# A change to a kernel

A Trainium2 kernel in Tile. Each change is traced through the code before it is run; then its result is given, and at the end why.

## The inputs

From the reference program:

~~~python
D_MODEL = 1024
BATCH = 1
SEQ = 256
DEPTH = 2
N_HEADS = 16
HEAD_DIM = D_MODEL // N_HEADS
N_KV_GROUPS = 4
HEADS_PER_GROUP = N_HEADS // N_KV_GROUPS
N_BRANCH = 3
CMP_LEN = 32
CMP_STRIDE = 16
CMP_HIDDEN = 4 * HEAD_DIM
SLC_LEN = 64
SLC_TOP_N = 16
WINDOW = 512
Q_BLOCK = 64
D_FF = 2816
CONV_WIDTH = 3
RMS_EPS = 1e-6
NEG_INF = -1e30
FORCE_SCORE = 1e30
kernel_name = "yoco_shortconv_nsa_macaron_trunk"
_drawn_inputs = setup_inputs
def setup_inputs(seed: int = 0) -> dict:
    key = jax.random.key(seed)
    ks = jax.random.split(key, 20)
    f32 = jnp.float32
    D = D_MODEL
    n_a = DEPTH // 2
    n_b = DEPTH - n_a
    kv_cols = N_BRANCH * 2 * N_KV_GROUPS * HEAD_DIM
    def dense(k, shape, fan_in):
        return jax.random.normal(k, shape, f32) * fan_in ** -0.5
    def small(k, shape, s):
        return jax.random.normal(k, shape, f32) * s
    return {
        "x": jax.random.normal(ks[0], (BATCH, SEQ, D), f32),
        "c": jax.random.normal(ks[1], (BATCH, D), f32),
        "ada_w": dense(ks[2], (DEPTH, D, 9 * D), D),
        "ada_b": small(ks[3], (DEPTH, 9 * D), 0.01),
        "norm_g": 1.0 + small(ks[4], (DEPTH, 3, 2, D), 0.05),
        "ffn_w_in": dense(ks[5], (DEPTH, 2, D, 2 * D_FF), D),
        "ffn_w_out": dense(ks[6], (DEPTH, 2, D_FF, D), D_FF),
        "a_w_in": dense(ks[7], (n_a, D, 3 * D), D),
        "a_conv": dense(ks[8], (n_a, CONV_WIDTH, D), CONV_WIDTH),
        "a_w_out": dense(ks[9], (n_a, D, D), D),
        "kv_norm_g": 1.0 + small(ks[10], (D,), 0.05),
        "kv_ada_w": dense(ks[11], (D, 2 * D), D),
        "kv_ada_b": small(ks[12], (2 * D,), 0.01),
        "kv_w": dense(ks[13], (D, kv_cols), D),
        "cmp_pos": small(ks[14], (2, CMP_LEN, HEAD_DIM), 0.1),
        "cmp_w1": dense(ks[15], (2, CMP_LEN * HEAD_DIM, CMP_HIDDEN), CMP_LEN * HEAD_DIM),
        "cmp_w2": dense(ks[16], (2, CMP_HIDDEN, HEAD_DIM), CMP_HIDDEN),
        "b_w_in": dense(ks[17], (n_b, D, N_HEADS * HEAD_DIM + N_BRANCH * N_HEADS), D),
        "b_w_out": dense(ks[18], (n_b, N_HEADS * HEAD_DIM, D), N_HEADS * HEAD_DIM),
    }
def setup_inputs(seed=0):
    import zlib
    import numpy as np
    out = dict(_drawn_inputs(seed))
    spreads = {}
    factors = {'ada_b': 2.838, 'kv_norm_g': 3.079, 'kv_ada_b': 8.0, 'cmp_pos': 9.158}
    for name, (base, spread) in spreads.items():
        noise = np.random.default_rng([zlib.crc32(name.encode()), seed]).standard_normal(out[name].shape)
        drawn = base * np.exp(spread * noise) if base else spread * noise
        out[name] = jnp.asarray(drawn.astype(out[name].dtype))
    for name, factor in factors.items():
        out[name] = (out[name] * factor).astype(out[name].dtype)
    return out
~~~

## The kernel

This version passes the check below. Parts that the changes do not touch are left out, as marked.

~~~python
from contextlib import ExitStack
import numpy as np
import concourse.bass as bass
import concourse.tile as tile
from concourse import mybir
from concourse._compat import with_exitstack
F32 = mybir.dt.float32
F32R = mybir.dt.float32r
AF = mybir.ActivationFunctionType
OP = mybir.AluOpType
AX = mybir.AxisListType
D = 1024
S = 256
KC = 8
FC = 22
NH = 16
EPS = 1e-6
ADA = [(1, 0, 2), (4, 3, 5), (7, 6, 8), (19, 18, None), (10, 9, 11), (13, 12, 14), (16, 15, 17)]
# ... lines 19 to 25 stand in the diff
    G_HEAD = 0.8
    def __init__(self, ctx, tc, aps):
        self.tc, self.nc, self.a = tc, tc.nc, aps
        self.const = ctx.enter_context(tc.tile_pool(name="const", bufs=1))
        self.wp = ctx.enter_context(tc.tile_pool(name="wp", bufs=1))
# ... lines 31 to 43 stand in the diff
        return self.pool
# ... lines 45 to 98 stand in the diff
        self.n_dma = self.n_spl = 0
    def w_dma(self, upto):
        while self.n_dma < min(upto, len(self.plan)):
            src, keys, _, n = self.plan[self.n_dma]
            t = self.wp.tile([128, 2048], F32, name="raw", bufs=self.RAW)
            w = n * max(len(keys), 1)
            self.nc.sync.dma_start(t[:, :w], src)
            self.raw[self.n_dma] = t
            self.n_dma += 1
    def fwd(self, n, g=0.0):
# ... lines 109 to 121 left out
        for i, last, hi, lo, raw in todo:
# ... lines 123 to 152 left out
    def g_dma(self, upto):
        while self.n_gd < min(upto, len(self.g_order)):
            t = self.gp.tile([128, D], F32, name="graw", bufs=self.GEM)
            self.nc.sync.dma_start(t, self.a["ada"][self.n_gd])
            self.g_raw[self.n_gd] = t
            self.n_gd += 1
# ... lines 159 to 191 left out
    def pump(self, rate):
        self.credit += rate
        while self.credit >= 1:
            self.g_step()
            self.credit -= 1
    def bank(self, name="in"):
        return self.ps.tile([128, 512], F32, name=name, bufs=2)
    def mm3(self, out, xh, xl, wh, wl, start, stop):
        mm = self.nc.tensor.matmul
# ... lines 201 to 210 stand in the diff
                self.mm3(o, self.hx[:, k, 0, ts], self.hx[:, k, 1, ts], wh[:, sl], wl[:, sl], k == 0, k == KC - 1)
# ... lines 212 to 228 stand in the diff
        o = self.bank("tr")
        for i in range(n):
            self.nc.tensor.transpose(o[:, i * 128:i * 128 + 128], src[:, i * 128:i * 128 + 128], self.ident)
        return o[:, :n * 128].rearrange("p (n t) -> p n t", n=n)
    def hilo(self, h, src):
        self.nc.scalar.activation(h[0], src, AF.Copy)
        self.nc.vector.tensor_sub(h[1], src, h[0].bitcast(F32))
    def row_of(self, m):
        self.g_need(m)
        for c in range(2):
            o = self.bank("tr")
            for i in range(4):
                self.nc.tensor.transpose(o[:, i * 128:i * 128 + 128],
                                         self.mod[:, m, 4 * c + i:4 * c + i + 1].to_broadcast([128, 128]), self.ident)
            self.nc.scalar.activation(self.G[:, c * 512:c * 512 + 512], o, AF.Copy)
    def squares(self, src, name, c):
        nc = self.nc
# ... lines 246 to 252 stand in the diff
            add(s[:, 2:3], s[:, 0:1], self.eps)
            return None
# ... lines 255 to 320 stand in the diff
        return self.pool.tile([128, 2, 2, S], F32R, name="H", bufs=4)
    def evac_in(self, o):
        nc = self.nc
        sg = self.tmp.tile([128, 256], F32, name="sg")
        ht = self.tmp.tile([128, 256], F32, name="ht", bufs=4)
        nc.scalar.activation(sg, o[:, 0:256], AF.Silu)
        nc.vector.tensor_mul(ht, o[:, 256:512], sg)
        return ht
    def turn_in(self, ht, H, t):
        ts = slice(t * 128, t * 128 + 128)
        o = self.turned(ht, 2)
# ... lines 332 to 392 stand in the diff
            if p < 2:
                cs = self.tmp.tile([128, 256], F32, name="sg")
# ... lines 395 to 404 stand in the diff
                    if t:
                        for i in range(2):
                            k = 4 * q + 2 * p + i
                            y = y1[:, k, :]
                            nc.vector.tensor_scalar(y, v[:, i, 2:], self.cw[:, 2, k:k + 1], None, op0=OP.mult)
                            nc.vector.scalar_tensor_tensor(y, v[:, i, 1:1 + S], self.cw[:, 1, k:k + 1], y,
# ... lines 411 to 456 stand in the diff
        for u in range(2):
            wh, wl = self.unit(*name, u)
            for k in range(4 * u, 4 * u + 4):
                for c in range(2):
                    sl = slice((k % 4 * 2 + c) * 128, (k % 4 * 2 + c) * 128 + 128)
                    hh, hl = self.hx[:, k, 0, :], self.hx[:, k, 1, :]
# ... lines 463 to 533 stand in the diff
            for j in range(8):
                jj = i * 8 + j
# ... lines 536 to 544 stand in the diff
        for e in range(2):
            o = self.bank("tr")[:, :120].rearrange("p (i n) -> p i n", i=2)
            for i in range(2):
                nc.tensor.transpose(o[:, i, :], self.hid[e][:60, i * 128:i * 128 + 128], self.ident[:60, :60])
            t = self.pool.tile([128, 2, 60], F32, name="hT", bufs=2)
            nc.vector.tensor_copy(t, o)
            self.hT.append(t)
    def cmp_keys(self):
        nc = self.nc
        kp = self.bank("tr")[:, :60]
# ... lines 555 to 570 left out
    def cmp_values(self):
        nc = self.nc
        vp = self.bank("tr")[:, :128].rearrange("p (a d) -> p a d", a=2)
        for a in range(2):
            for i in range(2):
                nc.tensor.matmul(vp[:, a, :], self.rep[a][:, i].rearrange("p c n -> p (c n)"), self.w2[:, i, 128:192],
                                 start=a == 0 and i == 0, stop=a == 1 and i == 1, skip_group_check=True)
        for a in range(2):
            nc.vector.tensor_mul(self.BD[:, 4 * a:4 * a + 4].rearrange("p c (h d) -> p (c h) d", h=2),
                                 vp[:, a, None, :].to_broadcast([128, 8, 64]),
                                 self.rmask[:, :, None].to_broadcast([128, 8, 64]))
    def att_pool(self):
        nc = self.nc
# ... lines 584 to 601 stand in the diff
        wh, wl = self.unit("q1", i - 2, u)
        for k in range(4 * u, 4 * u + 4):
            for c in range(2):
                sl = slice((k % 4 * 2 + c) * 128, (k % 4 * 2 + c) * 128 + 128)
                self.mm3(self.qo[:, c, :], wh[:, sl], wl[:, sl], self.hx[:, k, 0, :], self.hx[:, k, 1, :],
# ... lines 607 to 622 left out
        nc.scalar.activation(gv, o, AF.Exp, scale=-1.0)
# ... lines 624 to 653 left out
        self.cp = sf
# ... lines 655 to 658 left out
    def heads(self):
# ... lines 660 to 662 left out
        zb = self.Z.rearrange("p k t -> p (k t)")
        st = {}
# ... lines 665 to 673 stand in the diff
            for br in range(2):
                mm(s0[:, br, :], self.Q[p, c, 0:128], self.KT[p, br, c // 4, 0:128], start=br == 0, stop=br == 1,
                   skip_group_check=True)
            st[i] = (s0, s1)
        p3 = ap.tile([128, 512], F32, name="p3")
        self.small = ap.tile([128, 3, S], F32, name="small")
        def p_of(i):
            if i % 4 < 2:
                p = zb[:, i % 4 * 768:i % 4 * 768 + 768]
                p0, p1 = p[:, 512:], p[:, :512]
            else:
                p0 = self.small[:, i % 2, :]
# ... lines 686 to 749 left out
        done = fin = None
        for i in range(NH):
# ... lines 752 to 771 left out
            if i and i % 2 == 0:
                done = pv(i // 2 - 1)
# ... lines 774 to 777 left out
            if i < 4 or 8 <= i < 10:
                self.fwd(1)
            if i > 3:
                self.pump(self.G_HEAD)
# ... lines 782 to 829 stand in the diff
        self.Z = c.tile([128, 2, D], F32, name="z")
        self.hx = c.tile([128, KC, 2, S], F32R, name="hx")
        self.G = c.tile([128, D], F32, name="g")
        self.sc = self.gp.tile([128, D], F32, name="sc")
        self.mod = c.tile([128, 20, 8], F32, name="mod")
# ... lines 835 to 837 left out
        self.ident = sm[:, 320:448]
        self.r, self.r2 = [None, None], [None, None]
# ... lines 840 to 845 left out
        def first_dma():
            k = len(wf)
            if k % 2 == 0:
                wf.append(self.wp.tile([128, 2048], F32, name="raw", bufs=self.RAW))
            else:
                wf.append(wf[-1])
            nc.sync.dma_start(wf[k][:, k % 2 * 1024:k % 2 * 1024 + 1024], a["wf"][k])
        self.g_dma(2)
        first_dma()
        self.g_dma(4)
        first_dma()
        self.modb = sm[:, 0:160].rearrange("p (m k) -> p m k", m=20)
        self.ng = sm[:, 160:256].rearrange("p (l s e k) -> p l s e k", l=2, s=3, e=2)
        self.kvg = sm[:, 256:264]
        self.cw = sm[:, 264:288].rearrange("p (t k) -> p t k", t=3)
# ... lines 861 to 864 left out
        one = c.tile([128, KC], F32, name="one")
        nc.vector.tensor_scalar(one, self.modb[:, 1, :], 1.0, None, op0=OP.add)
        for t in range(2):
            for h in range(2):
                self.r2[t] = self.squares(self.X[:, t, h * 512:h * 512 + 512], "x%d" % t, h)
# ... lines 870 to 880 stand in the diff
            self.g_step()
            v = self.mod[:, 1, k:k + 1]
            nc.vector.scalar_tensor_tensor(v, v, one[:, k:k + 1], self.ng[:, 0, 0, 0, k:k + 1], op0=OP.add, op1=OP.mult)
            v = self.mod[:, 0, k:k + 1]
            nc.vector.tensor_add(v, v, self.modb[:, 0, k:k + 1])
            if k < 5:
# ... lines 887 to 908 stand in the diff
                self.turn_in(ht[b, t], self.Hs[b], t)()
        return first
    def run(self):
        self.w_init()
# ... lines 913 to 943 stand in the diff
    ca = np.ascontiguousarray
    r["x"] = ca(f["x"][0].reshape(2, 128, D).transpose(1, 0, 2))
    r["c"] = ca(f["c"])
    ada = np.concatenate([f["ada_w"].transpose(0, 2, 1).reshape(18, D, D), f["kv_ada_w"].T.reshape(2, D, D)])
# ... lines 948 to 958 left out
    def cols512(w, parts):
        v = w.reshape(2, 4, 128, -1).transpose(0, 2, 1, 3)
        return ca(np.stack([np.concatenate([v[..., o:o + n] for o, n in p], -1) for p in parts])).reshape(len(parts), 2, 128, 2048)
    def cols256(w, pairs):
        v = w.reshape(KC, 128, -1).transpose(1, 0, 2)
        return ca(np.stack([np.concatenate([v[:, :, o:o + 128] for o in p], -1) for p in pairs])).reshape(len(pairs), 128, 2048)
# ... lines 965 to 973 left out
    cu = [((D + p * 256, 256), (2 * D + p * 256, 256)) for p in range(4)]
    bb = [((q * 512, 512),) for q in range(2)]
    r["cv"] = cols512(aw, [cu[0], cu[1], bb[0], cu[2], cu[3], bb[1]])
# ... lines 977 to 983 stand in the diff
    heads = [(2 * (c // 4) + h) * 4 + c % 4 for c in range(8) for h in range(2)]
    order = np.concatenate([np.arange(64) + 64 * h for h in heads])
    bw = f["b_w_in"][0]
    r["q0"] = cols512(bw[:, order], [((0, 512),)])[0]
# ... lines 988 to 994 left out
    big = 1e32
# ... lines 996 to 1023 left out
~~~

## The check

Each version is built for the chip and then run in the instruction-level simulator with its race detector on. The run must end, and the outputs must be finite and agree with the reference within bounds. A version can fail by a data race, a semaphore race, a deadlock, NaN or inf, wrong values, a read of memory that it has not written, or a refusal by the build. The simulator fills memory that was never written with NaN and refuses most reads of bytes that still belong to an earlier tile. Tile gives a tile its slot at its first write; tiles of one tag take their slots in the order in which the code first writes them, while other ready work may be reordered; a deadlock over slots is found when the kernel is built.

## Change 1, to the kernel above

~~~diff
--- before.py
+++ after.py
@@ -19,7 +19,7 @@
 class Trunk:
     RAW = 3
     UNITS = 6
-    GEM = 4
+    GEM = 3
     G_FFN = (1.2, 1.1, 1.0, 0.35)
     G_CONV = 0.75
     G_KV = 0.5
@@ -31,13 +31,10 @@
         self.tmp = ctx.enter_context(tc.tile_pool(name="tmp", bufs=2))
         self.ps = ctx.enter_context(tc.tile_pool(name="ps", bufs=1, space=bass.MemoryType.PSUM))
         self.gp = ctx.enter_context(tc.tile_pool(name="gp", bufs=1))
-        self.low = ctx.enter_context(ExitStack())
         self.big = ctx.enter_context(ExitStack())
-        self.lower("cp")
         ctx.enter_context(tc.manual_schedule())
-    def lower(self, name):
-        self.low.close()
-        self.pers = self.low.enter_context(self.tc.tile_pool(name=name, bufs=1))
+    def quarter(self):
+        return self.wp.tile([128, 1024], F32, name="quarter", bufs=5)
     def swap(self, name):
         self.big.close()
         self.pool = self.big.enter_context(self.tc.tile_pool(name=name, bufs=1))
@@ -45,54 +42,59 @@
     def w_init(self):
         a = self.a
         p = self.plan = []
-        def wi(n, b, pools="AA"):
-            for h in range(2):
-                p.append((a["wi"][n, b, h], [("wi", n, b, 2 * h + i) for i in range(2)], pools[h], 1024))
         def half(name, src, h, pool="A"):
             p.append((src, [(*name, 2 * h + i) for i in range(2)], pool, 1024))
+        def wi(n, b, h, pool="A"):
+            half(("wi", n, b), a["wi"][n, b, h], h, pool)
         def wo(n, b):
             p.append((a["wo"][n, b], [("wo", n, b, i) for i in range(2)], "B", 1024))
-        def ffn(n, b0):
-            for b in range(b0, 10):
-                half(("wi", n, b + 1), a["wi"][n, b + 1, 0], 0)
-                if b0:
-                    for q in ((0, 1) if b == b0 else (b - 1,)):
-                        wo(n, q)
-                elif b:
-                    wo(n, b - 1)
-                half(("wi", n, b + 1), a["wi"][n, b + 1, 1], 1)
+        def ffn(n, late, pools="AAAB"):
+            if not late:
+                for i in range(4):
+                    wi(n, i // 2, i % 2, pools[i])
+                if n == 1:
+                    wi(n, 2, 0)
+                    wo(n, 0)
+                else:
+                    wo(n, 0)
+                    wi(n, 2, 0)
+                wi(n, 2, 1)
+            for b in range(2, 10):
+                wi(n, b + 1, 0)
+                if late and b == 2:
+                    wo(n, 0)
+                wo(n, b - 1)
+                wi(n, b + 1, 1)
             wo(n, 9)
             wo(n, 10)
-        def cv(j, h):
-            half(("cv", j), a["cv"][j, h], h)
-        wi(0, 2)
-        ffn(0, 2)
-        cv(0, 0), cv(0, 1)
-        for j in range(1, 6):
+        def cv(j, h, pool="A"):
+            half(("cv", j), a["cv"][j, h], h, pool)
+        wi(0, 2, 0), wi(0, 2, 1)
+        ffn(0, True)
+        for j in range(6):
             cv(j, 0)
             if j in (3, 4):
                 half(("ao",), a["ao"][j - 3], j - 3, "B")
-            cv(j, 1)
+            cv(j, 1, "AB"[j == 1])
         half(("ao",), a["ao"][2], 2)
         half(("ao",), a["ao"][3], 3)
-        wi(1, 0, "AB")
-        ffn(1, 0)
+        ffn(1, False, "ABAB")
         for h in range(2):
             half(("vv",), a["vv"][h], h)
-        for i in range(4):
-            half(("kw", i), a["kw"][i], 0)
-        p.extend((a["w1"][i], [], None, 2048) for i in range(4))
-        wi(2, 0)
-        ffn(2, 0)
+        for h in range(2):
+            half(("kk",), a["kk"][h], h, "AB"[h])
+        for i in range(2):
+            half(("kw", i), a["kw"][i], 0, "B")
+        ffn(2, False)
         for h in range(2):
             half(("q0",), a["q0"][h], h)
         p.append((a["bg"], [("bg", 0)], "A", 384))
+        p.extend((a["w1"][i], [], None, 2048) for i in range(4))
         for i in range(2):
             half(("q1", i), a["q1"][i], 0)
         for i in range(4):
             half(("bo",), a["bo"][i], i, "AAAB"[i])
-        wi(3, 0, "BA")
-        ffn(3, 0)
+        ffn(3, False, "BAAB")
         self.units = [(i, u) for i, q in enumerate(p) for u in range(len(q[1]))]
         self.whole = [i for i, q in enumerate(p) if not q[1]]
         self.raw, self.spl = {}, {}
@@ -201,10 +203,10 @@
         mm(out, xh, wh, start=start, stop=False, skip_group_check=True)
         mm(out, xh, wl, start=False, stop=False, skip_group_check=True)
         mm(out, xl, wh, start=False, stop=stop, skip_group_check=True)
-    def prod(self, name, t):
-        o = self.bank()
+    def prod(self, name, t, o=None, us=range(4)):
+        o = o or self.bank()
         ts = slice(t * 128, t * 128 + 128)
-        for u in range(4):
+        for u in us:
             wh, wl = self.unit(*name, u)
             for k in (2 * u, 2 * u + 1):
                 sl = slice(k % 2 * 512, k % 2 * 512 + 512)
@@ -212,17 +214,19 @@
             if t:
                 self.spl.pop((*name, u))
         return o
-    def prod_out(self, t, rows, first, last, free=True):
+    def prod_out(self, t, rows, first, last, each=None):
         ts = slice(t * 128, t * 128 + 128)
         if first:
-            self.y[t] = self.ps.tile([128, D], F32, name="y", bufs=2)
+            self.y[t] = [self.ps.tile([128, 512], F32, name="y", bufs=4) for _ in range(2)]
         un = [self.unit(*key) for _, key in rows]
         for c in range(2):
             sl = slice(c * 512, c * 512 + 512)
             for i, (h, _) in enumerate(rows):
-                self.mm3(self.y[t][:, sl], h[:, 0, ts], h[:, 1, ts], un[i][0][:, sl], un[i][1][:, sl],
+                self.mm3(self.y[t][c], h[:, 0, ts], h[:, 1, ts], un[i][0][:, sl], un[i][1][:, sl],
                          first and i == 0, last and i == len(rows) - 1)
-        if t and free:
+            if each:
+                each(c)
+        if t:
             for _, key in rows:
                 self.spl.pop(key)
     def turned(self, src, n):
@@ -246,7 +250,7 @@
         if c == 0:
             self.st = {**getattr(self, "st", {}), name: self.tmp.tile([128, 4], F32, name="st" + name)}
         s = self.st[name]
-        nc.scalar.activation(self.tmp.tile([128, 512], F32, name="junk"), src, AF.Square, scale=1.0 / 32,
+        nc.scalar.activation(self.tmp.tile([128, 512], F32, name="junk", bufs=1), src, AF.Square, scale=1.0 / 32,
                              accum_out=s[:, c:c + 1])
         add = lambda o, x, y, op=OP.add: nc.gpsimd.tensor_tensor(o, x, y, op=op)
         if c == 0:
@@ -255,66 +259,75 @@
         add(s[:, 3:4], s[:, 2:3], s[:, 1:2])
         add(s[:, 2:3], s[:, 3:4], self.mhalf, OP.pow)
         return s[:, 2:3]
-    def post_y(self, t, c):
+    def mean_y(self, t, c):
+        self.r[t] = self.squares(self.y[t][c], "y%d" % t, c)
+    def gated(self, t, c):
         sl = slice(c * 512, c * 512 + 512)
-        y = self.y[t][:, sl]
-        self.r[t] = self.squares(y, "y%d" % t, c)
-        self.nc.vector.tensor_mul(self.Z[:, t, sl], y, self.G[:, sl])
-    def post_x(self, t, c, sq=True):
+        self.nc.vector.tensor_mul(self.Z[:, t, sl], self.y[t][c], self.G[:, sl])
+    def post_x(self, t, c):
         sl = slice(c * 512, c * 512 + 512)
         x = self.X[:, t, sl]
         self.nc.vector.scalar_tensor_tensor(x, self.Z[:, t, sl], self.r[t], x, op0=OP.mult, op1=OP.add)
-        if sq:
-            self.r2[t] = self.squares(x, "x%d" % t, c)
+    def mean_x(self, t, c):
+        self.r2[t] = self.squares(self.X[:, t, c * 512:c * 512 + 512], "x%d" % t, c)
     def normed(self, t, c):
         sl = slice(c * 512, c * 512 + 512)
         self.nc.vector.tensor_scalar(self.Z[:, t, sl], self.X[:, t, sl], self.r2[t], None, op0=OP.mult)
-    def h_of(self, k, p, ts, ma, mb, n=128):
-        nc = self.nc
-        a, b = self.mod[:, ma, k:k + 1], self.mod[:, mb, k:k + 1]
-        h = self.tmp.tile([128, n], F32, name="h32", bufs=4)
-        hi = self.hx[:, k, 0, ts]
-        if k % 2 or n > 128:
-            nc.scalar.activation(h, p, AF.Identity, bias=b, scale=a)
-            nc.scalar.activation(hi, h, AF.Copy)
-        else:
-            nc.scalar.activation(hi, p, AF.Identity, bias=b, scale=a)
-            nc.vector.tensor_scalar(h, p, a, b, op0=OP.mult, op1=OP.add)
-        nc.vector.tensor_sub(self.hx[:, k, 1, ts], h, hi.bitcast(F32))
-        return h
-    def h_half(self, t, c, ma, mb, between=()):
+    def h_turned(self, t):
+        return [self.turned(self.Z[:, t, c * 512:c * 512 + 512], 4) for c in range(2)]
+    def h_split(self, t, p, ma, mb, between={}):
+        nc = self.nc
         ts = slice(t * 128, t * 128 + 128)
-        o = self.turned(self.Z[:, t, c * 512:c * 512 + 512], 4)
-        def rest():
-            for i in range(4):
-                self.h_of(4 * c + i, o[:, i, :], ts, ma, mb)
-                if i < len(between):
-                    between[i]()
-        return rest
-    def turn_over(self, second, ma, mb, first_in, mid=None):
+        a, b = self.mod[:, ma, :], self.mod[:, mb, :]
+        hi, lo = self.hx[:, :, 0, ts], self.hx[:, :, 1, ts]
+        h = [self.tmp.tile([128, 4, 128], F32, name="h32") for _ in range(2)]
+        for k in range(4):
+            nc.scalar.activation(h[0][:, k, :], p[0][:, k, :], AF.Identity, bias=b[:, k:k + 1], scale=a[:, k:k + 1])
+            nc.scalar.activation(hi[:, k, :], h[0][:, k, :], AF.Copy)
+            if k == 0:
+                nc.vector.tensor_mul(h[1], p[1], a[:, 4:8, None].to_broadcast([128, 4, 128]))
+            nc.vector.tensor_sub(lo[:, k, :], h[0][:, k, :], hi[:, k, :].bitcast(F32))
+            if k == 0:
+                nc.vector.tensor_add(h[1], h[1], b[:, 4:8, None].to_broadcast([128, 4, 128]))
+            if k in between:
+                between[k]()
+        nc.scalar.activation(hi[:, 4:8, :], h[1], AF.Copy)
+        nc.vector.tensor_sub(lo[:, 4:8, :], h[1], hi[:, 4:8, :].bitcast(F32))
+    def turn_over(self, rows, ma, mb, first, mid=None, more=(1, 2)):
         self.g_need(ma)
         self.g_need(mb)
+        def each0(c):
+            if c == 0 and mid:
+                mid()
+            self.mean_y(0, c)
+            self.gated(0, c)
+        def each1(c):
+            if c == 0:
+                for i in range(2):
+                    self.post_x(0, i)
+                    self.mean_x(0, i)
+                self.gated(1, 0)
+                self.mean_y(1, 0)
+        self.prod_out(0, rows, False, True, each0)
+        self.prod_out(1, rows, False, True, each1)
+        self.normed(0, 0)
+        self.normed(0, 1)
+        self.mean_y(1, 1)
+        self.gated(1, 1)
         P = lambda f, *a: lambda: f(*a)
-        self.post_y(0, 0)
-        self.post_y(0, 1)
-        second()
-        self.post_x(0, 0)
-        self.post_x(0, 1)
-        self.post_y(1, 0)
-        self.normed(0, 0)
-        e0 = self.h_half(0, 0, ma, mb, [P(self.post_y, 1, 1), P(self.post_x, 1, 0), P(self.post_x, 1, 1)])
-        self.normed(0, 1)
-        e1 = self.h_half(0, 1, ma, mb, [P(self.normed, 1, 0), P(self.normed, 1, 1)])
-        e0()
-        e1()
-        b0 = first_in(0)
-        e0 = self.h_half(1, 0, ma, mb)
-        e1 = self.h_half(1, 1, ma, mb)
-        if mid:
-            mid(b0)
-        e0()
-        e1()
-        return b0
+        self.h_split(0, self.h_turned(0), ma, mb, {1: P(self.post_x, 1, 0), 2: P(self.post_x, 1, 1)})
+        for i in range(2):
+            self.mean_x(1, i)
+        first[0]()
+        self.fwd(more[0])
+        self.normed(1, 0)
+        self.normed(1, 1)
+        self.fwd(more[1])
+        first[1]()
+        p = self.h_turned(1)
+        first[2]()
+        self.h_split(1, p, ma, mb)
+        first[3]()
     def ffn_pool(self):
         self.swap("fp")
     def H_tile(self):
@@ -332,61 +345,82 @@
         return lambda: self.hilo((H[:, :, 0, ts], H[:, :, 1, ts]), o)
     def rows(self, n, b):
         return [(self.Hs[b][:, i], ("wo", n, b, i)) for i in range(2)]
-    def ffn(self, n, b0, first, mg, nxt):
+    def pair(self, name, evac):
+        o = {}
+        def p0():
+            o[0] = self.prod((*name, 0), 0)
+        def p1():
+            evac(0, 0, o.pop(0))
+            o[1] = self.prod((*name, 1), 0, None, range(2))
+        def p2():
+            self.prod((*name, 1), 0, o[1], range(2, 4))
+        def p3():
+            evac(1, 0, o.pop(1))
+        return p0, p1, p2, p3
+    def ffn_first(self, n):
+        self.ht = {}
+        return self.pair(("wi", n), lambda b, t, o: self.ht.__setitem__((b, t), self.evac_in(o)))
+    def ffn_head(self, n):
         g = self.G_FFN[n]
+        ht = self.ht
+        H = self.Hs = {b: self.H_tile() for b in range(2)}
+        o = self.prod(("wi", n, 0), 1)
+        for b in range(2):
+            self.turn_in(ht[b, 0], H[b], 0)()
+        self.fwd(2, g)
+        ht[0, 1] = self.evac_in(o)
+        o = self.prod(("wi", n, 1), 1)
+        self.turn_in(ht[0, 1], H[0], 1)()
+        self.fwd(2, g)
+        ht[1, 1] = self.evac_in(o)
         self.y = [None, None]
+        self.prod_out(0, self.rows(n, 0), True, False)
+        self.turn_in(ht[1, 1], H[1], 1)()
+        self.fwd(2, g)
+        self.prod_out(1, self.rows(n, 0), True, False)
+    def ffn(self, n, mg, nxt, first=None):
+        g = self.G_FFN[n]
         Hs = self.Hs
-        late = None
-        wait = list(range(b0))
-        done = 0
-        for b in range(b0, 11):
+        wait = [1]
+        if first is not None:
+            wait = [0, 1]
+            self.y = [None, None]
+        new = first is not None
+        for b in range(2, 11):
             last = b == 10
-            o = first if b == b0 and first is not None else self.prod(("wi", n, b), 0)
-            if late:
-                late()
-                late = None
-            h0 = self.evac_in(o) if last or b == b0 else None
+            o = self.prod(("wi", n, b), 0) if first is None else first
+            first = None
             self.fwd(3 if last else 2, g)
-            h0 = h0 or self.evac_in(o)
+            h0 = self.evac_in(o)
             o = self.prod(("wi", n, b), 1)
-            if not wait:
-                self.fwd(2, g)
-            else:
-                self.fwd(3 if last else 2 * len(wait), g)
+            self.fwd(3 if last else 2 * len(wait), g)
             h1 = self.evac_in(o)
             H = Hs[b] = self.H_tile()
+            self.turn_in(h0, H, 0)()
+            if last:
+                self.fwd(3)
+                return nxt(self.rows(n, 9) + self.rows(n, 10), lambda: self.turn_in(h1, H, 1)())
+            for i, q in enumerate(wait):
+                self.prod_out(0, self.rows(n, q), new and i == 0, False)
+            e = self.turn_in(h1, H, 1)
+            self.fwd(1, g / 2)
+            e()
+            self.fwd(1, g / 2)
+            for i, q in enumerate(wait):
+                self.prod_out(1, self.rows(n, q), new and i == 0, False)
+                Hs.pop(q)
+            new = False
+            wait = [b]
             if b == 7:
                 self.row_of(mg)
-            self.turn_in(h0, H, 0)()
-            if last:
-                rows = self.rows(n, 9) + self.rows(n, 10)
-                self.prod_out(0, rows, False, True)
-                def second():
-                    self.turn_in(h1, H, 1)()
-                    self.fwd(2)
-                    self.prod_out(1, rows, False, True)
-                return nxt(second)
-            if wait:
-                for i, q in enumerate(wait):
-                    self.prod_out(0, self.rows(n, q), done == 0 and i == 0, False)
-                e = self.turn_in(h1, H, 1)
-                self.fwd(1, g / 2)
-                e()
-                self.fwd(1, g / 2)
-                for i, q in enumerate(wait):
-                    self.prod_out(1, self.rows(n, q), done == 0 and i == 0, False)
-                done += len(wait)
-            else:
-                late = lambda h1=h1, H=H: self.turn_in(h1, H, 1)()
-            wait = [b]
-    def conv(self, first, nxt):
-        nc = self.nc
-        self.y = [None, None]
+    def conv_first(self):
+        nc = self.nc
         y1 = self.Z.rearrange("p t c -> p (t c)").rearrange("p (k t) -> p k t", k=KC)
         V = {}
-        Hs = {}
+        Hs = self.Hs = {}
         zero = self.tmp.tile([128, 2], F32, name="zero", bufs=1)
         nc.vector.memset(zero, 0.0)
+        then = self.then = {}
         def evac(j, t, o):
             ts = slice(t * 128, t * 128 + 128)
             q, p = divmod(j, 3)
@@ -395,10 +429,10 @@
                 vt = self.tmp.tile([128, 256], F32, name="ht", bufs=4)
                 nc.scalar.activation(cs, o[:, 0:256], AF.Copy)
                 nc.vector.tensor_mul(vt, o[:, 256:512], cs)
-                def then():
+                def f():
                     tr = self.turned(vt, 2)
                     if t == 0:
-                        V[j] = self.pers.tile([128, 2, 2 + S], F32, name="V", bufs=2)
+                        V[j] = self.quarter()[:, :2 * (2 + S)].rearrange("p (i t) -> p i t", i=2)
                         nc.vector.tensor_copy(V[j][:, :, 0:2], zero[:, None, :].to_broadcast([128, 2, 2]))
                     v = V[j]
                     nc.scalar.activation(v[:, :, 2 + t * 128:130 + t * 128], tr, AF.Copy)
@@ -411,46 +445,52 @@
                                                            op0=OP.mult, op1=OP.add)
                             nc.vector.scalar_tensor_tensor(y, v[:, i, :S], self.cw[:, 0, k:k + 1], y,
                                                            op0=OP.mult, op1=OP.add)
-                return then
-            bs = self.pers.tile([128, 512], F32, name="bs", bufs=2)
-            nc.scalar.activation(bs, o, AF.Copy)
-            def then():
-                tr = self.turned(bs, 4)
-                m = self.pers.tile([128, 4, 128], F32, name="m", bufs=2)
-                nc.vector.tensor_mul(m, tr, y1[:, 4 * q:4 * q + 4, ts])
-                for i in range(2):
-                    if t == 0:
-                        Hs[2 * q + i] = self.H_tile()
-                    H = Hs[2 * q + i]
-                    self.hilo((H[:, :, 0, ts], H[:, :, 1, ts]), m[:, 2 * i:2 * i + 2, :])
-            return then
+            else:
+                bm = self.quarter()
+                bs, m = bm[:, :512], bm[:, 512:].rearrange("p (i t) -> p i t", i=4)
+                nc.scalar.activation(bs, o, AF.Copy)
+                def f():
+                    tr = self.turned(bs, 4)
+                    nc.vector.tensor_mul(m, tr, y1[:, 4 * q:4 * q + 4, ts])
+                    for i in range(2):
+                        if t == 0:
+                            Hs[2 * q + i] = self.H_tile()
+                        H = Hs[2 * q + i]
+                        self.hilo((H[:, :, 0, ts], H[:, :, 1, ts]), m[:, 2 * i:2 * i + 2, :])
+            then[j, t] = f
+        self.evac = evac
+        return self.pair(("cv",), evac)
+    def conv(self, nxt):
         g = self.G_CONV
-        then = None
-        o = first
-        for j in range(6):
-            if j:
-                o = self.prod(("cv", j), 0)
-            if then:
-                then()
-            if j == 0:
-                then = evac(j, 0, o)
-            self.fwd(3 if j in (2, 3) else 2, g)
-            if j:
-                then = evac(j, 0, o)
+        Hs, evac, then = self.Hs, self.evac, self.then
+        self.y = [None, None]
+        o = self.prod(("cv", 0), 1)
+        then[0, 0]()
+        then[1, 0]()
+        self.fwd(2, g)
+        evac(0, 1, o)
+        o = self.prod(("cv", 1), 1)
+        then[0, 1]()
+        self.fwd(2, g)
+        evac(1, 1, o)
+        for j in range(2, 6):
+            o = self.prod(("cv", j), 0)
+            then[j - 1, 1]()
+            self.fwd(2, g)
+            evac(j, 0, o)
             o = self.prod(("cv", j), 1)
-            then()
-            self.fwd(3 if j in (2, 3) else 2, g)
-            then = evac(j, 1, o)
+            then[j, 0]()
+            self.fwd(4 if j in (2, 3) else 2, g)
+            evac(j, 1, o)
             if j == 4:
                 self.row_of(5)
         rows = lambda a, b: [(Hs[k // 2][:, k % 2], ("ao", k)) for k in range(a, b)]
         self.prod_out(0, rows(0, 4), True, False)
-        then()
+        then[5, 1]()
         self.fwd(2, g)
         self.prod_out(1, rows(0, 4), True, False)
-        self.fwd(2, g)
-        self.prod_out(0, rows(4, 8), False, True)
-        return nxt(lambda: self.prod_out(1, rows(4, 8), False, True))
+        self.fwd(2)
+        return nxt(rows(4, 8), None)
     def proj(self, name):
         o = self.bank().rearrange("p (c t) -> p c t", c=2)
         mm = self.nc.tensor.matmul
@@ -463,71 +503,82 @@
                     self.mm3(o[:, c, :], wh[:, sl], wl[:, sl], hh, hl, k == 0 and c == 0, k == KC - 1)
             self.spl.pop((*name, u))
         return o
+    def kv_evac(self, b, t, o):
+        nc = self.nc
+        if b == 0:
+            nc.scalar.activation(self.VN[:, t], o.rearrange("p (b k) -> p b k", b=2), AF.Copy)
+            return
+        ks = self.tmp.tile([128, 4, 128], F32, name="h32")
+        nc.scalar.activation(ks.rearrange("p n t -> p (n t)"), o, AF.Copy)
+        def f():
+            tr = self.turned(ks.rearrange("p n t -> p (n t)"), 4)
+            nc.scalar.activation(self.KT[:, :, :, t * 128:t * 128 + 128], tr.rearrange("p (b a) t -> p b a t", b=2),
+                                 AF.Copy)
+        self.then[t] = f
+    def kv_first(self):
+        v = lambda t, **k: t.rearrange("p (a b c) -> p a b c", **k)
+        self.KT = v(self.quarter(), a=2, b=2)
+        self.VN = v(self.quarter(), a=2, b=2)
+        self.BD = self.quarter().rearrange("p (a b) -> p a b", a=8)
+        self.KC = self.const.tile([128, 2, 32], F32, name="KC")
+        self.then = {}
+        o = {}
+        def p0():
+            o[0] = self.prod(("vv",), 0)
+        def p1():
+            self.kv_evac(0, 0, o[0])
+            o[1] = self.prod(("kk",), 0, None, range(2))
+        def p2():
+            self.prod(("kk",), 0, o[1], range(2, 4))
+        def p3():
+            self.kv_evac(1, 0, o[1])
+        return p0, p1, p2, p3
     def kv_side(self, first):
-        nc, a = self.nc, self.a
-        kp = self.pool
-        pp = self.pers
-        self.KT = pp.tile([128, 2, 2, S], F32, name="KT")
-        self.VN = pp.tile([128, 2, 2, S], F32, name="VN")
-        self.BD = pp.tile([128, 8, 128], F32, name="BD")
-        self.KC = pp.tile([128, 2, 32], F32, name="KC")
-        self.w2 = kp.tile([128, 2, 192], F32, name="w2")
-        nc.sync.dma_start(self.w2, a["w2"])
-        self.rmask = kp.tile([128, 8], F32, name="rmask")
-        nc.sync.dma_start(self.rmask, a["cst"][:, 768:776])
-        T2 = self.T2 = kp.tile([128, 2, 4, S], F32, name="T2")
+        nc = self.nc
         g = self.G_KV
-        def vn(t, o):
-            nc.scalar.activation(self.VN[:, t], o.rearrange("p (b k) -> p b k", b=2), AF.Copy)
-        vn(0, first)
-        self.fwd(2, g)
-        o = self.prod(("vv",), 1)
-        vn(1, o)
-        self.fwd(2, g)
+        T2 = []
         for e in range(2):
             b = self.proj(("kw", e))
+            if e == 0:
+                self.then[0]()
+            T2.append(self.H_tile().rearrange("p a b t -> p (a b) t").bitcast(F32))
             kc = self.BD[:, 4 * e:4 * e + 4].rearrange("p (a b) n -> p a (b n)", a=2)
             nc.scalar.activation(kc, b, AF.Copy)
-            v = T2[:, e].rearrange("p (a h) t -> p a h t", h=2)
+            v = T2[e].rearrange("p (a h) t -> p a h t", h=2)
             nc.gpsimd.dma_start(v[0:64, :, 0, :], kc[0:64])
             nc.gpsimd.dma_start(v[0:64, :, 1, :], kc[64:128])
             nc.gpsimd.dma_start(v[64:128, :, 0, 0:S - 1], kc[0:64, :, 1:])
             nc.gpsimd.dma_start(v[64:128, :, 1, 0:S - 1], kc[64:128, :, 1:])
-            self.fwd(2, g)
-        for br in range(2):
-            b = self.proj(("kw", 2 + br))
-            nc.scalar.activation(self.KT[:, br], b, AF.Copy)
-            if br:
-                self.pump(g)
-            bT = self.blocks_of(br)
-            if br == 0:
-                bT0 = bT
+            self.fwd(0 if e else 2, g)
         self.g_need(10)
         self.g_need(9)
-        e = [self.h_half(0, c, 10, 9) for c in range(2)]
-        self.compress(0, bT0)
-        e[0]()
-        e[1]()
-        e = [self.h_half(1, c, 10, 9) for c in range(2)]
-        self.compress(1, bT)
-        e[0]()
-        e[1]()
+        o = self.prod(("vv",), 1)
+        p = self.h_turned(0)
+        self.h_split(0, p, 10, 9)
+        self.kv_evac(0, 1, o)
         self.fwd(2, g)
-        self.cmp_hidden()
-        self.cmp_keys()
-        self.cmp_values()
+        o = self.prod(("kk",), 1)
         self.fwd(2, g)
-    def blocks_of(self, e):
-        bT = self.pool.tile([128, 16, 4, 15], F32, name="bT", bufs=2)
+        self.kv_evac(1, 1, o)
+        self.bT = [self.blocks_of(e, T2[e]) for e in range(2)]
+        first[0]()
+        self.then[1]()
+        self.fwd(2, g)
+        p = self.h_turned(1)
+        first[1]()
+        self.h_split(1, p, 10, 9)
+        first[2]()
+        first[3]()
+    def blocks_of(self, e, T2):
+        bT = self.quarter()[:, :960].rearrange("p (j g n) -> p j g n", j=16, g=4)
         for g in range(4):
-            src = self.T2[:, e, g, :]
+            src = T2[:, g, :]
             ov = bass.AP(tensor=src.tensor, offset=src.offset, ap=[list(src.ap[0]), [2, 16], [16, 15]])
             self.nc.vector.tensor_add(bT[:, :, g, :], ov, self.pos[:, e, :, None].to_broadcast([128, 16, 15]))
         return bT
-    def compress(self, e, bT):
-        nc = self.nc
-        if e == 0:
-            self.hid = []
+    def compress(self, e):
+        nc = self.nc
+        bT = self.bT[e]
         o = self.bank()[:, :S]
         for i in range(2):
             w, free = self.w_whole()
@@ -536,9 +587,11 @@
                 nc.tensor.matmul(o[:60], bT[:, jj].rearrange("p g n -> p (g n)"), w[:, j * 256:j * 256 + 256],
                                  start=jj == 0, stop=jj == 15)
             free()
-        hd = self.pool.tile([128, S], F32, name="hd", bufs=2)
-        nc.scalar.activation(hd[:60], o[:60], AF.Gelu_apprx_tanh)
-        self.hid.append(hd)
+        def then():
+            hd = self.pool.tile([128, S], F32, name="hd", bufs=2)
+            nc.scalar.activation(hd[:60], o[:60], AF.Gelu_apprx_tanh)
+            self.hid[e] = hd
+        return then
     def cmp_hidden(self):
         nc = self.nc
         self.hT = []
@@ -584,18 +637,37 @@
         ap = self.swap("ap")
         self.cst = cs = ap.tile([128, self.a["cst"].shape[1]], F32, name="cst")
         nc.sync.dma_start(cs, self.a["cst"])
+        self.w2 = ap.tile([128, 2, 192], F32, name="w2")
+        nc.sync.dma_start(self.w2, self.a["w2"])
         self.dist = cs[:, 0:256]
         self.biasc = cs[:, 256:768]
+        self.rmask = cs[:, 768:776]
         self.someok = cs[:, 776:778]
         self.Q = ap.tile([128, KC, S], F32, name="q")
         self.G3 = ap.tile([128, 2, 3, 16], F32, name="G3")
-    def q_first(self, t, o):
-        qs = self.pool.tile([128, 512], F32, name="qs", bufs=2)
+        self.hid = {}
+    def q_evac(self, t, o):
+        qs = self.tmp.tile([128, 4, 128], F32, name="h32").rearrange("p n t -> p (n t)")
         self.nc.scalar.activation(qs, o, AF.Copy, scale=-0.125)
         def then():
             tr = self.turned(qs, 4)
             self.nc.scalar.activation(self.Q[:, 0:4, t * 128:t * 128 + 128], tr, AF.Copy)
         return then
+    def q_first(self):
+        o = {}
+        def p0():
+            o[0] = self.prod(("q0",), 0)
+        def p1():
+            o[1] = self.q_evac(0, o[0])
+            o[2] = self.compress(0)
+        def p2():
+            o[3] = self.compress(1)
+        def p3():
+            self.att_pool()
+            o[2]()
+            o[3]()
+            self.then = o[1]
+        return p0, p1, p2, p3
     def q_half(self, i, u):
         if u == 0:
             self.qo = self.bank().rearrange("p (c t) -> p c t", c=2)
@@ -665,9 +737,8 @@
         def scores(i):
             c, h = divmod(i, 2)
             p = slice(64 * h, 64 * h + 64)
-            s = self.ps.tile([128, D], F32, name="y", bufs=2)
-            s1 = s[:, 0:512].rearrange("p (b k) -> p b k", b=2)
-            s0 = s[:, 512:768].rearrange("p (b k) -> p b k", b=2)
+            s1, s0 = (self.ps.tile([128, 512], F32, name="y", bufs=4)[:, :n].rearrange("p (b k) -> p b k", b=2)
+                      for n in (512, 256))
             for br in range(2):
                 mm(s1[:, br, :], self.Q[p, c, 128:256], self.KT[p, br, c // 4, :], start=br == 0, stop=br == 1,
                    skip_group_check=True)
@@ -782,48 +853,54 @@
         done = pv(NH // 2 - 1)
         evac_hi(*done)
         evac_lo(*done)
-    def nsa(self, first, nxt):
-        then = self.q_first(0, first)
-        self.fwd(1)
+    def nsa(self, nxt):
         o = self.prod(("q0",), 1)
-        then()
-        then = self.q_first(1, o)
+        self.then()
+        self.cmp_hidden()
+        then = self.q_evac(1, o)
         self.gates()
         then()
-        self.fwd(1)
+        self.cmp_keys()
+        self.fwd(2)
+        self.cmp_values()
         self.heads()
         self.y = [None, None]
         self.ffn_pool()
         self.row_of(14)
         rows = lambda a, b: [(self.hx[:, k], ("bo", k)) for k in range(a, b)]
         self.prod_out(0, rows(0, 4), True, False)
+        self.fwd(4)
+        self.prod_out(1, rows(0, 4), True, False)
         self.fwd(2)
-        self.prod_out(1, rows(0, 4), True, False)
-        self.fwd(4)
-        self.prod_out(0, rows(4, 8), False, True)
-        return nxt(lambda: self.prod_out(1, rows(4, 8), False, True))
-    def end(self, second):
-        nc = self.nc
-        def out(t):
+        return nxt(rows(4, 8), None)
+    def end(self, rows, mid):
+        nc = self.nc
+        def out(t, c):
+            tr = self.turned(self.X[:, t, c * 512:c * 512 + 512], 4)
+            o = self.tmp.tile([128, 4, 128], F32, name="h32")
+            if c:
+                nc.vector.tensor_copy(o, tr)
+            else:
+                nc.scalar.activation(o, tr, AF.Copy)
+            nc.sync.dma_start(self.a["out"][:, 4 * c:4 * c + 4, t * 128:t * 128 + 128], o)
+        def each0(c):
+            if c == 0:
+                mid()
+            self.mean_y(0, c)
+            self.gated(0, c)
+        def each1(c):
+            if c == 0:
+                self.post_x(0, 0)
+                self.post_x(0, 1)
+            self.mean_y(1, c)
+            self.gated(1, c)
+        self.prod_out(0, rows, False, True, each0)
+        self.prod_out(1, rows, False, True, each1)
+        for t in range(2):
             for c in range(2):
-                tr = self.turned(self.X[:, t, c * 512:c * 512 + 512], 4)
-                o = self.tmp.tile([128, 4, 128], F32, name="junk")
-                if c:
-                    nc.vector.tensor_copy(o, tr)
-                else:
-                    nc.scalar.activation(o, tr, AF.Copy)
-                nc.sync.dma_start(self.a["out"][:, 4 * c:4 * c + 4, t * 128:t * 128 + 128], o)
-        for c in range(2):
-            self.post_y(0, c)
-        second()
-        for c in range(2):
-            self.post_x(0, c, False)
-        for c in range(2):
-            self.post_y(1, c)
-        out(0)
-        for c in range(2):
-            self.post_x(1, c, False)
-        out(1)
+                if t:
+                    self.post_x(1, c)
+                out(t, c)
     def start(self):
         nc, a, c = self.nc, self.a, self.const
         self.X = c.tile([128, 2, D], F32, name="x")
@@ -870,11 +947,11 @@
         for t in range(2):
             for h in range(2):
                 self.normed(t, h)
-        xT = [self.ps.tile([128, D], F32, name="y", bufs=2) for _ in range(2)]
+        xT = [self.ps.tile([128, 512], F32, name="y", bufs=4) for _ in range(4)]
         for t in range(2):
             for k in range(KC):
-                at = k % 4 * 256 + t * 128
-                nc.tensor.transpose(xT[k // 4][:, at:at + 128], self.Z[:, t, k * 128:k * 128 + 128], self.ident)
+                at = k % 2 * 256 + t * 128
+                nc.tensor.transpose(xT[k // 2][:, at:at + 128], self.Z[:, t, k * 128:k * 128 + 128], self.ident)
         wave = [[self.bank("tr" if b else "in") for _ in range(2)] for b in range(2)]
         for k in range(KC):
             self.g_step()
@@ -887,22 +964,28 @@
                 self.g_dma(self.n_g + self.GEM)
             if k + 2 < KC:
                 first_dma()
-            h = self.h_of(k, xT[k // 4][:, k % 4 * 256:k % 4 * 256 + 256], slice(0, S), 1, 0, S)
+            h = self.tmp.tile([128, 4, 128], F32, name="h32").rearrange("p n t -> p (n t)")[:, :S]
+            nc.scalar.activation(h, xT[k // 2][:, k % 2 * 256:k % 2 * 256 + 256], AF.Identity,
+                                 bias=self.mod[:, 0, k:k + 1], scale=self.mod[:, 1, k:k + 1])
+            nc.scalar.activation(self.hx[:, k, 0, :], h, AF.Copy)
+            nc.vector.tensor_sub(self.hx[:, k, 1, :], h, self.hx[:, k, 0, :].bitcast(F32))
             for b in range(2):
                 for t in range(2):
                     at = k % 2 * 1024 + b * 512
                     nc.tensor.matmul(wave[b][t], h[:, t * 128:t * 128 + 128], wf[k][:, at:at + 512],
                                      start=k == 0, stop=k == KC - 1, skip_group_check=True)
-            if k % 2 and k > 2:
+            if k % 2 and 2 < k < 6:
                 self.w_dma(k // 2)
+            if k == 6:
+                self.w_dma(3)
+                self.fwd(2)
         self.g_done |= {0, 1}
-        self.w_dma(3)
         self.Hs = {b: self.H_tile() for b in range(2)}
-        self.fwd(4)
         ht = {}
         for t in range(2):
             for b in range(2):
                 ht[b, t] = self.evac_in(wave[b][t])
+        self.fwd(2)
         first = self.prod(("wi", 0, 2), 0)
         for b in range(2):
             for t in range(2):
@@ -913,31 +996,23 @@
         self.g_init()
         self.ffn_pool()
         first = self.start()
-        def over(name, ma, mb, n=None):
-            return lambda second: self.turn_over(second, ma, mb, lambda t: self.prod(name, t))
-        first = self.ffn(0, 2, first, 2, over(("cv", 0), 4, 3))
-        first = self.conv(first, over(("wi", 1, 0), 7, 6))
-        def to_kv(second):
-            return self.turn_over(second, 19, 18, lambda t: self.prod(("vv",), t))
-        self.Hs = {}
-        first = self.ffn(1, 0, first, 8, to_kv)
-        self.big.close()
-        self.lower("kv")
-        self.swap("kp")
-        self.kv_side(first)
-        self.ffn_pool()
-        self.Hs = {}
-        first = self.ffn(2, 0, None, 11, over(("q0",), 13, 12))
-        self.att_pool()
-        first = self.nsa(first, over(("wi", 3, 0), 16, 15))
-        self.Hs = {}
-        self.ffn(3, 0, first, 17, self.end)
+        def over(first, ma, mb, **more):
+            return lambda rows, mid: self.turn_over(rows, ma, mb, first(), mid, **more)
+        self.ffn(0, 2, over(self.conv_first, 4, 3), first)
+        self.conv(over(lambda: self.ffn_first(1), 7, 6, more=(2, 2)))
+        self.ffn_head(1)
+        self.ffn(1, 8, over(self.kv_first, 19, 18))
+        self.kv_side(self.ffn_first(2))
+        self.ffn_head(2)
+        self.ffn(2, 11, over(self.q_first, 13, 12, more=(0, 0)))
+        self.nsa(over(lambda: self.ffn_first(3), 16, 15, more=(2, 2)))
+        self.ffn_head(3)
+        self.ffn(3, 17, self.end)
 @with_exitstack
 def trunk_kernel(ctx, tc, aps):
     t = Trunk(ctx, tc, aps)
     t.run()
     t.big.close()
-    t.low.close()
 def lay(inp):
     f = {n: np.asarray(v) for n, v in inp.items()}
     r = {}
@@ -977,7 +1052,8 @@
     r["ao"] = rows2(f["a_w_out"][0])
     kv = f["kv_w"]
     r["vv"] = cols512(kv, [((768, 256), (1280, 256))])[0]
-    r["kw"] = cols256(kv, [(o * 256, o * 256 + 128) for o in (0, 1, 2, 4)])
+    r["kk"] = cols512(kv, [((512, 256), (1024, 256))])[0]
+    r["kw"] = cols256(kv, [(o * 256, o * 256 + 128) for o in (0, 1)])
     r["w1"] = ca(f["cmp_w1"].reshape(2, 2, 8, 128, 256).transpose(0, 1, 3, 2, 4)).reshape(4, 128, 2048)
     w2 = f["cmp_w2"].reshape(2, 2, 128, 64)
     r["w2"] = ca(np.concatenate([w2[0], w2[0], w2[1]], -1).transpose(1, 0, 2))
~~~

### Trace

1. The hunks in order.
 - `GEM` 4 to 3; pools "cp" and "kv" go, and tag `quarter` (5 slots of 4 KiB) joins `wp`.
 - The weight plan is reordered, with `w1` after `bg`, and A/B splits change.
 - `prod` takes a bank and a unit range; `y` becomes four one-bank tiles.
 - `squares` gives `junk` one buffer; `post_y`/`post_x` are cut up; `h_half` becomes `h_turned` + `h_split`, with `h32` now [128,4,128] and the `bufs=4` gone.
 - `turn_over` runs four stages `first[0..3]`.
 - `ffn`, `conv` and kv are restaged; `V`, `bs`/`m`, `KT`, `VN`, `BD`, `bT` sit in `quarter`, and T2 in H tiles.
 - `compress` returns a deferred Gelu; `qs` moves to `h32`.
 - `nsa`, `end`, `start`, `run` and `lay` follow suit.

2. PSUM. `bank` gives `in` 2 and `tr` 2, and `y` has 4 tiles of [128,512] fp32, which is 2 KiB each. That is 8 banks, the whole of PSUM by the Trainium skill's PSUM page. `scores` takes two `y` tiles per head where it took one of two banks, which closes. `start` writes `at = k % 2 * 256 + t * 128` into `xT[k // 2]`, at most 384 + 128 = 512, which fits.

3. Does any stage hold too many `in` banks? `pair`: p1 evacuates bank 0 before it asks for bank 1, and p3 evacuates bank 1. `q_first`: p1 evacuates `o[0]`, then `compress(0)` and `compress(1)` take two banks, both read by the Gelus in p3. Two at most. `h_turned` holds both `tr` banks while `first[2]` runs; neither `pair`'s p2 nor `compress` takes a `tr`. Closed.

4. `quarter`, 5 slots. Conv writes V0, V1, two `bm`, V3, V4, two `bm`, and each V ends at its t=1 closure. When V3 is written in `then[3, 0]`, V0 and V1 are finished. In kv, VN, KT, BD, bT0 and bT1 are live together, five in all, and conv's tiles are done. T2 comes from `H_tile` (4 slots), the old H tiles being finished. The `ov` read reaches index 30 + 16*14 = 254, and the lower 64 partitions are written to 255, the upper ones to 254. No unwritten byte is read.

5. Weight plan against `fwd`. For `ffn(2)`, number the units from 0: wi0 and wi1 are 0-7, wo0 8-9, wi2 10-13, then 6 per block. `ffn_head` issues 2+2+2, from 8 to 14. Block b=2 does 2+2+1+1 = 6, to 20, and so on; b=10 begins at 62. Three `fwd(3)` reach 71: wo9, wo10 (4), q0 (4), bg (1). So `bg` is split just before the `w1` tiles need its raw slot, and `more=(0, 0)` adds nothing. That answers the question whether `w1_2` waits behind an unsplit `bg`.

6. The other crossings. Conv enters with cv0 and one unit of cv1. `fwd(1)` fills the six A units, `fwd(2)` puts cv1's second half in B. Later, 4+4 at j=2 and j=3 supply ao0 and ao1 in B. `ffn_head(1)` has wi2h0, then wo0, before `prod_out(0, ...)`. For nsa, 2+6+4 = 12 covers q1 (4) and bo (8), then wi(3,0)h0 goes to B. At most 6 A and 4 B units are live. The body of `fwd` is left out, but no overrun shows in the printed counts.

7. `h32`. `self.tmp.tile([128, 4, 128], F32, name="h32")` has no `bufs`, so it takes the pool's `tc.tile_pool(name="tmp", bufs=2)`: two slots. Users are `h_split` (two at once), `kv_evac`'s `ks`, `q_evac`'s `qs`, `start` and `end`. Is `ks` or `qs` ever held across an `h_split`?

8. The kv side. `kv_evac(1, 0, ...)` is stage p3, after `h_split(1, ...)`. Its reader `self.then[0]()` comes after `proj(("kw", 0))`, before `h_split(0, p, 10, 9)`. `kv_evac(1, 1, o)` is followed by `self.then[1]()` before `h_split(1, p, 10, 9)`. Neither `ks` spans an `h_split`. Closed.

9. The q side. `turn_over` runs `first[1]()`, then `p = self.h_turned(1)`, `first[2]()`, `self.h_split(1, p, ma, mb)`, `first[3]()`. Here p1 is `o[1] = self.q_evac(0, o[0])`, which writes `qs` and returns the closure holding its transposes. That closure is only stored in p3 (`self.then = o[1]`) and called in `nsa`:
 `o = self.prod(("q0",), 1)`
 `self.then()`
So `qs` is unread when `h_split(1, ...)` begins.

10. Slots by hand. `h_split(0)` has finished, leaving both free. `qs` takes slot 0. `h[0]` takes slot 1 at its first `activation` (k=0). Then, still at k=0, `nc.vector.tensor_mul(h[1], p[1], ...)` is the first write of a third live tile. To free slot 0, the `qs` transposes must run. They stand on TensorE after `prod(("q0",), 1)`, whose matmuls read `hx` of t=1 for k = 0..7, and k = 4..7 come from `hi[:, 4:8, :]` and `lo[:, 4:8, :]`, both made from `h[1]`. The cycle is: `h[1]` waits for `qs`, `qs` waits for the matmuls, the matmuls wait for `h[1]`.

11. Can slot 1 be freed instead? `h[0]` is read by `tensor_sub(lo[:, k, :], ...)` for k = 0..3, all written after the `tensor_mul` on VectorE. In code order these stand behind the stuck `tensor_mul`, so slot 1 cannot free either. If the builder let those subtractions pass the blocked product, `h[0]` would end and `h[1]` could take its slot. The kernel enters `tc.manual_schedule()`, whose name suggests that the written order stands; its body is not printed. VectorE's queue is strict FIFO by the Trainium skill's PSUM page, so no rescue comes at run time.

12. Do other `h_split` calls share this? In `turn_over` to cv and to wi, the stages use `sg` and `ht`, not `h32`. `end` takes one tile at a time, and so does `start`. `q_evac(1, o)` in `nsa` comes after `self.then()`, with no `h_split` before its closure. Only the q stage holds three.

13. Remaining places. `kv_first` makes `KT`, `VN` and `BD` before any write, and `w2`, `rmask` and `cst` are loaded in `att_pool` before `cmp_hidden`. `self.hid` is set there before the Gelu closures. `conv_first` replaces `self.Hs`, but `rows` was already evaluated and `mid` holds its own H. `kk` and the shortened `kw` in `lay` match K columns 512, 1024 and 0, 256. In `turn_over`, `r[0]` is complete after `each0(1)`, before `post_x(0, i)`. Nothing else fails.

14. Weighing. The plan, banks, `quarter` and the new arrays hold by count. The one fault is three live `h32` tiles on two slots in the step to q, a slot cycle in the written order that the build would find. It is escaped if the builder moves the `h[0]` subtractions ahead. The forecast is a deadlock.

Verdict before the run: it deadlocks (chance of passing: 20 in 100).

### Result

The version deadlocked.

~~~text
DeadlockException: Deadlock detected!
Tile h32_6191 (needed by I-6194, InstTensorTensor from kernel.py::288) is waiting for a slot of tag 'h32' (without tag= or offset=, a tile's tag is its name) of pool 'tmp' (bufs=2); all of that tag's slots are held by h32_6136, h32_6190.
Tile in_6222 (needed by I-6223, InstMatmult from kernel.py::203) is waiting for a slot of tag 'in' (without tag= or offset=, a tile's tag is its name) of pool 'ps' (bufs=2); all of that tag's slots are held by in_6138, in_6169.
Tile raw_6349 (needed by I-6350, InstDMACopy from kernel.py::107) is waiting for a slot of tag 'raw' (without tag= or offset=, a tile's tag is its name) of pool 'wp' (bufs=3); all of that tag's slots are held by raw_6157, raw_6178, raw_6188.
If the tiles on a line above must be live at the same time, raise bufs= for their tag or give some of them another tag.
  line 1095, in kernel: with tile.TileContext(nc) as tc:
~~~

## Trying a fix

Steps 9 and 10 found this: likely `h32_6136` is `qs`, `h32_6190` is `h[0]`, and `h32_6191`, at the product of I-6194, is `h[1]`. The waits for `in_6222` and `raw_6349` likely follow. `qs` must leave tag `h32`; `junk` is idle over its whole life.

~~~diff
--- before.py
+++ after.py
@@ -648,5 +648,5 @@
         self.hid = {}
     def q_evac(self, t, o):
-        qs = self.tmp.tile([128, 4, 128], F32, name="h32").rearrange("p n t -> p (n t)")
+        qs = self.tmp.tile([128, 512], F32, name="junk", bufs=1)
         self.nc.scalar.activation(qs, o, AF.Copy, scale=-0.125)
         def then():
~~~

`h_split(1, ...)` gets both `h32` slots. The first `qs` follows `mean_x(1, 1)` and ends in `self.then()`; the second ends after `gates`. No printed `squares` call falls inside either life, and shape and buffer count match, so no space is added. `gates` is partly left out; another user of `junk` there is unlikely. The waits on `in` and `raw` should clear, though later stages ran in no earlier check and may hide a fault. Chance of passing: 84 in 100.

The patched version passed the check.

The run confirms that `qs` outside tag `h32` ends the deadlock and that no later stage fails the check; the patched version was not run on a chip. The patch cures the fault. It gives up the shared tag for `qs`. With one `junk` buffer, the second `qs` waits for the transposes of the first. The written order asks for that already, since the ScalarE copy of `tr` in `self.then()` stands before the second `q_evac`. That `gates` leaves `junk` alone was a guess at left-out lines.

## Why change 1 failed

A tile holds its slot until the last instruction that reads or writes it has run, so a tag needs as many slots as it has tiles that must be live at once. Here `qs`, `h[0]` and `h[1]` are three tiles on two slots, and the reader of `qs` stands behind matmuls that need `h[1]`. The rule comes from the message, and the count of two from the printed `bufs=2` of `tmp`. Before the change, `qs` had a tag of its own in `self.pool`, `att_pool` was called before `nsa` wrote it, and `h32` had four buffers.

On a chip. The build stops while the instructions are being ordered, so no program exists and nothing reaches a chip.

The trace in hindsight. The verdict before the run was right. Steps 9 and 10 decided it, and they hold. The result settles step 11's doubt whether the subtractions might be moved ahead: `h[0]` still held its slot. Step 3's count of two `in` banks holds, but it did not say that the next `prod` must wait for a Gelu to free one of them, which fits the message's `in` line. Steps 5 and 6 rest on the left-out lines of `fwd` and `unit`: the start "from 8" in `ffn_head(2)` does not follow from the printed `fwd` calls alone, and the B limit is a guess. Step 13 is wrong to call column 256 a K column: as `vv` takes its V columns from 768 and 1280, each 256 after a K block, column 256 begins the V block of the compressed branch. The new `kw` still takes the same two blocks as the first two of the old one.

To carry over. When a change moves a tile into a shared tag and leaves its reader in a deferred closure, list every tile of that tag that must be live between its write and the closure, and compare the count with `bufs`.
